# A change to a kernel

A Trainium2 kernel in raw Bass. Each change is traced through the code before it is run; then its result is given, and at the end why.

## The inputs

From the reference program:

~~~python
D_MODEL = 1024
BATCH = 1
SEQ = 256
DEPTH = 2
N_MIXERS = 2
N_HEADS = 8
HEAD_DIM = D_MODEL // N_HEADS
DIFF_HALF = HEAD_DIM // 2
MOBA_BLOCK = 256
MOBA_TOPK = 3
Q_BLOCK = 128
D_FF = -(-8 * D_MODEL // (3 * 256)) * 256
N_BUCKETS = 32
MAX_EXACT = N_BUCKETS // 2
MAX_DISTANCE = 2048
N_MOBA_LAYERS = (DEPTH + 1) // 2
N_DIFF_LAYERS = DEPTH // 2
RMS_EPS = 1e-6
NEG_INF = -1e30
DEPTH_2 = 1
N_MIXERS_2 = 3
CONF_CONV_WIDTH = 31
POOL_WINDOWS = (2, 4, 8, 16)
POOL_GROUPS = len(POOL_WINDOWS)
POOL_GROUP_DIM = D_MODEL // POOL_GROUPS
SHORT_CONV_WIDTH = 3
FFN_CONV_WIDTH = 3
D_FF_2 = 2816
LN_EPS = 1e-5
N_A = (DEPTH_2 + N_MIXERS_2 - 1) // N_MIXERS_2
N_B = (DEPTH_2 + N_MIXERS_2 - 2) // N_MIXERS_2
N_C = (DEPTH_2 + N_MIXERS_2 - 3) // N_MIXERS_2
_drawn_inputs = setup_inputs
def setup_inputs(seed=0):
    out = dict(first_inputs(seed))
    for name, value in second_inputs(seed + 1).items():
        if name != "x":
            out[name + "_2"] = value
    return out
def setup_inputs(seed=0):
    import zlib
    import numpy as np
    out = dict(_drawn_inputs(seed))
    spreads = {}
    factors = {'mod_b_2': 2.814,
     'norm_pre_mix_2': 5.671,
     'norm_post_mix_2': 6.04,
     'norm_pre_ffn_2': 4.676,
     'norm_post_ffn_2': 6.213,
     'a_pw1_b_2': 8.0,
     'a_dw_b_2': 7.641,
     'a_ln_g_2': 5.156,
     'a_ln_b_2': 8.0,
     'a_pw2_b_2': 8.0,
     'f_dw_b_2': 8.0}
    for name, (base, spread) in spreads.items():
        noise = np.random.default_rng([zlib.crc32(name.encode()), seed]).standard_normal(out[name].shape)
        drawn = base * np.exp(spread * noise) if base else spread * noise
        out[name] = __import__('jax').numpy.asarray(drawn.astype(out[name].dtype))
    for name, factor in factors.items():
        out[name] = (out[name] * factor).astype(out[name].dtype)
    return out
~~~

## The kernel

This version passes the check below. Parts that the changes do not touch are left out, as marked.

~~~python
from contextlib import ExitStack
import concourse.bass as bass
from concourse import mybir
F32 = mybir.dt.float32
F32R = mybir.dt.float32r
ALU = mybir.AluOpType
ACT = mybir.ActivationFunctionType
AX = mybir.AxisListType
P = 128
S = 256
D = 1024
H = 8
KT = D // P
TT = S // P
FT = 22
FF = FT * P
CONV = 31
NP = 13
EPS, LN_EPS = 1e-6, 1e-5
LAMBDA_INIT = 0.8 - 0.6 * 0.7408182206817179
REL = 384
BLK = 512
NBLK = 6 * D // BLK
FIRST = 2 * D // BLK
FIRST_Q = (1, 1, 1, 1)
PADW = S + CONV - 1
LAST = 5
HEAD_QUARTERS = (0, 0, 1, 5, 9, 13, 17, 21, 24)
NORM, PW1B, DWB, LNG, LNB, SUB = 0, 48, 64, 72, 80, 88
FDW, ADW = 89, 89 + 8 * FT
COLS = ADW + CONV * KT
PAR_ROWS = (16, 89, 4 * FT, 4 * FT, 16 * KT, 15 * KT)
USE = {0: (0, 0, 0, 0), 1: (4, 4, 4, 4), 2: (15, 15, 15, 4), 3: (19, 19, 19, 8),
       4: (30, 30, 30, 8), 5: (34, 34, 32, 10)}
ROWS = {0: 0, 1: 8, 2: 30, 3: 38, 5: 60}
STEPS = {1: 0, 3: 22, 4: 44, 5: 52}
HEADS = {0: 0, 2: 8}
GATE_BANK = {0: 1, 1: 0, 2: 2, 3: 0, 4: 0, 5: 0}
NI_A, NI_F, NI_C = H // 2, FT // 2, KT // 2
def build(nc, x, c, rel_bias, ada_w, ada_b, norm_g, moba_w_qkv, moba_w_o, diff_w_qkv, diff_w_o,
# ... lines 41 to 44 left out
    with ExitStack() as ctx:
        def sb(name, shape, dt=F32):
            return ctx.enter_context(nc.sbuf_tensor(name, shape, dt))
        def sem(name):
            return ctx.enter_context(nc.semaphore(name))
        rel_small = nc.dram_tensor("rel_small", (H, REL), F32, kind="Internal").ap()
# ... lines 51 to 58 left out
        h_lo = sb("h_lo", [P, KT, S], F32R)
        head_bias = sb("head_bias", [P, H, REL])
        Ga = sb("Ga", [P, D])
        Gf = sb("Gf", [P, D])
# ... lines 63 to 74 left out
        Y = ctx.enter_context(nc.psum_tensor("Y", [P, 4, 512], F32))
        work = ctx.enter_context(nc.psum_tensor("work", [P, 4, 512], F32))
# ... lines 77 to 93 left out
        ln_diag = mix[:, 576:576 + S].rearrange("p (t n) -> p t n", t=TT)
        convT = head_bias[:, :, 0:S]
        tap_hi = head_bias[:, :, S:S + CONV]
        tap_lo = head_bias[:, :, S + 32:S + 32 + CONV]
        tap_parts = head_bias[:, :, S:S + 64].rearrange("p t (w c) -> p t w c", w=2)[:, :, :, 0:NP]
        part = xs[:, :, 576:576 + S]
        ln_squares = [xs[:, r // 2, (r % 2) * 2 * S:(r % 2 + 1) * 2 * S].rearrange("p (k n) -> p k n", k=2)
# ... lines 101 to 103 left out
        bias0 = prow[32:32 + 2 * KT, 0, :]
        onehot = mix[0:32, 6 * P:6 * P + REL]
        relrow = mix[0:H, 6 * P + REL:6 * P + 2 * REL]
        par_bank = [Y[:, 3, 0:PAR_ROWS[0]]]
        for bank, g0, g1 in ((1, 1, 4), (2, 4, 6)):
# ... lines 109 to 111 left out
        def x_parts(s, k0, k1):
            if s == 0 and k0 == 4:
                return Y[:, 2, :].rearrange("p (k n) -> p k n", k=2)
            banks, at = ((work, 0), (Y, 0), (Y, 2), (work, 2))[k0 // 2]
            at += k0 % 2
            return banks[:, at:at + k1 - k0, 0:S]
        def x_bank(s, k):
            return x_parts(s, k - k % 2, k - k % 2 + 2)[:, k % 2, :]
        def h_parts_before(s):
            return 5 * s
        mod_bank = {s: Y[:, 3, :] if s == 0 else work[:, 3, :] for s in range(6)}
        ssx, rsx = small[:, 0:2], small[:, 4:6]
        msy, rsy = small[:, 8:10], small[:, 10:12]
        ssy = sb("ssy", [P, 2 * TT])
        mhalf, eps2 = small[:, 12:13], small[:, 13:14]
        mmax, mneg = small[:, 14:18], small[:, 18:22]
        msum, mrec = small[:, 22:26], small[:, 26:30]
        lrec = small[:, 30:32]
        sso, mso, rso = small[:, 32:34], small[:, 34:36], small[:, 36:38]
        subg = small[:, 38:39]
        lamv, lame, lamf = small[:, 40:42], small[:, 42:44], small[:, 44:46]
        lneps, ln_ms, ln_rs = small[:, 48:49], small[:, 50:52], small[:, 52:54]
        ld = [sem(f"unit_loaded{u}") for u in range(8)]
        hi = [sem(f"unit_hi{u}") for u in range(8)]
        lo = [sem(f"unit_lo{u}") for u in range(8)]
        used = [sem(f"unit_multiplied{u}") for u in range(8)]
        ada_ld = [sem(f"ada_loaded{k}") for k in range(4)]
        odd_ld = [sem(f"first_odd_loaded{k}") for k in range(4)]
        gemv, first_mm, bias0_loaded = sem("gemv_steps"), sem("first_quarters_multiplied"), sem("first_bias_loaded")
        acc_zero, acc_bias = sem("acc_zero"), [sem(f"acc_bias{n}") for n in range(1, 7)]
        c_loaded, par_loaded, x_loaded = sem("c_loaded"), sem("par_loaded"), sem("x_loaded")
        rel_loaded, rel_mm, rel_row = sem("rel_loaded"), sem("rel_mm"), sem("rel_row")
        rel_stored, bias_loaded = sem("rel_stored"), sem("bias_loaded")
        lam_loaded, lam_seq, lam_exp = sem("lam_loaded"), sem("lam_seq"), sem("lam_exp")
        b2_loaded, gain_loaded = sem("b2_loaded"), sem("gain_loaded")
        id_zero, consts = sem("id_zero"), sem("consts")
        par_T, cols_ready, csil_ready = sem("par_T"), sem("cols_ready"), sem("csil_ready")
        ssx_done, rsx_done = sem("ssx_done"), sem("rsx_done")
        ssy_done, msy_done, rsy_done = sem("ssy_done"), sem("msy_done"), sem("rsy_done")
        xs_ready = sem("xs_ready")
        hT, h32v, h32a, hhi, hlo = sem("hT"), sem("h32v"), sem("h32a"), sem("h_hi_done"), sem("h_lo_done")
        x_ready, y_done, y_tmp = sem("x_ready"), sem("y_done"), sem("y_tmp")
        mod_cols, mod_cols_used = sem("mod_cols"), sem("mod_cols_used")
        mod_ga, mod_gf = sem("mod_ga"), sem("mod_gf")
        mod_ga_used, mod_gf_used = sem("mod_ga_used"), sem("mod_gf_used")
        gate_done, act_done = sem("gate_done"), sem("act_done")
        ahi, alo = sem("a_hi_done"), sem("a_lo_done")
        taps_ready = sem("taps_ready")
        cv_g0, cv_g, cv_u, cv_seq = sem("cv_g0"), sem("cv_g"), sem("cv_u"), sem("cv_seq")
        q_ev, k_ev, s_mm, sb_done, mx_done = sem("q_ev"), sem("k_ev"), sem("s_mm"), sem("sb_done"), sem("mx_done")
        ng_done, ex_done, rc_done = sem("ng_done"), sem("ex_done"), sem("rc_done")
        p_done, pT_mm, pT_ev = sem("p_done"), sem("pT_mm"), sem("pT_ev")
        pv_mm, v_ev = sem("pv_mm"), sem("v_ev")
        ocp, oss, oms, ors = sem("ocp"), sem("oss"), sem("oms"), sem("ors")
        osn, oT_mm, dif_seq = sem("osn"), sem("oT_mm"), sem("dif_seq")
        pad_zero, tap_seq, conv_done = sem("pad_zero"), sem("tap_seq"), sem("conv_done")
        thi, tlo = sem("taps_hi_done"), sem("taps_lo_done")
        uhi, ulo = sem("u_hi_done"), sem("u_lo_done")
        diag_done, diag_used, part_done = sem("diag_done"), sem("diag_multiplied"), sem("part_done")
        mean_mm, d_done = sem("mean_mm"), sem("d_done")
# ... lines 172 to 176 left out
        def need(eng, s, v):
            if not (isinstance(v, int) and v <= 0):
                eng.wait_ge(s, v)
        def sweep(eng, peel, n, s, body):
            for i in range(peel):
                body(i, True)
            end = n - 1 if s % 2 else n
            if end - peel > 1:
                with eng.Fori(peel, end) as i:
                    body(i, True)
            elif end > peel:
                body(peel, True)
            if s % 2:
                body(n - 1, s < LAST)
        def first_raw(b, k):
            return ada_raw[:, k, :, :] if b % 2 == 0 else raw[:, 4 + k, :].rearrange("p (k n) -> p k n", k=2)
        def first_ld(b, k):
            return ada_ld[k] if b % 2 == 0 else odd_ld[k]
# ... lines 195 to 201 left out
        def _(sp):
            def load(u, n, src):
                need(sp, hi[u], n)
                need(sp, lo[u], n)
                dst = raw[:, u, :]
                if len(src.shape) == 3:
                    dst = dst.rearrange("p (k n) -> p k n", k=KT)
                sp.dma_start(dst, src).then_inc(ld[u], 16)
            def col_unit(w, at):
                return w[:, bass.ds(at, P)].rearrange("(k p) n -> p k n", p=P)
            def row_unit(w, at):
                return w[bass.ds(at, P), :]
            def unit(s, p, i, j):
                at = i * (2 * P) + j * P
                if s in (0, 2):
                    src = col_unit(qkv_w[s][0], at + p * D) if p < 3 else row_unit(o_w[s][0], at)
                elif s == 4:
                    src = col_unit(a_pw1_w_2[0], at + p * D)
                else:
                    src = col_unit(in_w[s], at + p * FF) if p < 2 else row_unit(out_w[s], at)
                load(2 * p + j, i + USE[s][p], src)
            def pw2_pair(r, p, n):
                for j in range(2):
                    load(2 * p + j, n, row_unit(a_pw2_w_2[0], (2 * r + j) * P))
            def ada_quarters(layer, b, ks):
                m8 = (b + NBLK * layer) * 8
                for k in ks:
                    need(sp, gemv, m8 + (2 * k - 6))
                    sp.dma_start(ada_raw[:, k, :, :],
                                 ada[layer][k * 2 * P:(k + 1) * 2 * P, bass.ds(b * BLK, BLK)]
                                 .rearrange("(k p) n -> p k n", p=P)).then_inc(ada_ld[k], 16)
            def first_block(b):
                for k in range(4):
                    if b > 1 and k == 0:
                        sp.wait_ge(first_mm, b - 1)
                    if b > 1:
                        sp.wait_ge(gemv, 8 * (b - 2) + 2 * k + 2)
                    sp.dma_start(first_raw(b, k),
                                 ada[0][k * 2 * P:(k + 1) * 2 * P, b * BLK:(b + 1) * BLK]
                                 .rearrange("(k p) n -> p k n", p=P)).then_inc(first_ld(b, k), 16)
            def ada_block(layer, b):
                ada_quarters(layer, b, range(4))
            def units(s, slots, i, j):
                for p in slots:
                    unit(s, p, i, j)
# ... lines 247 to 249 left out
            units(0, (0, 1), 0, 1)
            sp.wait_ge(first_mm, FIRST)
            sp.wait_ge(gemv, 8 * FIRST)
            units(0, (2,), 0, 1)
            units(0, (2,), 0, 0)
# ... lines 255 to 325 left out
        def _(pool):
            def row(src):
                return bass.AP(src.tensor, src.offset, [[0, P], [1, D]])
            def acc_init(n, layer, lo_c, hi_c):
                for at in range(lo_c, hi_c, D):
                    pool.memset(acc[:, at:at + D], 0.0).then_inc(acc_zero, 1)
                pool.wait_ge(acc_zero, 6 * ((n - 1) // 2) + hi_c // D - FIRST * BLK // D)
                bias = ada_b[layer:layer + 1, lo_c:hi_c] if layer < 2 else mod_b_2[0:1, lo_c:hi_c]
                pool.dma_start(acc[0:1, lo_c:hi_c], bias).then_inc(acc_bias[n - 1], 16)
            def gains(layer):
                need(pool, x_ready, 4 * layer)
                post = ((norm_g[layer, 1], norm_g[layer, 3]) if layer < 2
                        else (norm_post_mix_2[0], norm_post_ffn_2[0]))
                for g, src in zip((Ga, Gf), post):
                    pool.dma_start(g[:], row(src)).then_inc(gain_loaded, 16)
                if layer == 2:
                    pool.dma_start(b2row, a_pw2_b_2[0:1, :]).then_inc(b2_loaded, 16)
            def rstd_y(s, t):
                c = slice(t, t + 1)
                pool.wait_ge(msy_done, 2 * s + t + 1)
                pool.tensor_tensor(rsy[:, c], msy[:, c], mhalf, ALU.pow).then_inc(rsy_done, 1)
            pool.memset(ident[:], 0.0).then_inc(id_zero, 1)
            pool.wait_ge(id_zero, 1)
            pool.affine_select(out=ident[:], in_=ident[:], compare_op=ALU.not_equal, fill=1.0, base=0,
                               pattern=[[-1, P]], channel_multiplier=1).then_inc(consts, 1)
            pool.memset(ones[:], 1.0).then_inc(consts, 1)
            pool.memset(mhalf, -0.5).then_inc(consts, 1)
            pool.memset(eps2, 2 * EPS).then_inc(consts, 1)
            pool.memset(xt_eps[:, :, D:D + 1], (D * EPS) ** 0.5).then_inc(consts, 1)
            pool.memset(lneps, LN_EPS).then_inc(consts, 1)
            acc_init(2, 0, 2 * D, 6 * D)
            pool.wait_ge(consts, 6)
            for s in range(LAST + 1):
                for t in range(TT):
                    pool.wait_ge(ssx_done, 2 * s + t + 1)
                    pool.tensor_tensor(rsx[:, t:t + 1], ssx[:, t:t + 1], mhalf, ALU.pow).then_inc(rsx_done, 1)
                if s in (2, 4):
                    pool.wait_ge(mod_gf, s // 2)
                    pool.wait_ge(hlo, h_parts_before(s + 1))
                    acc_init(s + 2, s // 2, 5 * D, 6 * D)
                    gains(s // 2)
                elif s in (1, 3):
                    pool.wait_ge(mod_ga, s // 2 + 1)
                    pool.wait_ge(mod_cols, s + 1)
                    pool.wait_ge(hlo, h_parts_before(s + 1))
                    acc_init(s + 2, s // 2 + 1, 0, 5 * D)
                if s == 0:
                    pool.wait_ge(rel_row, 1)
                    pool.dma_start(rel_small, relrow).then_inc(rel_stored, 16)
                    pool.wait_ge(rel_stored, 16)
                    pool.wait_ge(ld[3], 16)
                    for lo_c, hi_c in ((0, 2 * P), (2 * P, 3 * P)):
                        src = bass.AP(rel_small.tensor, rel_small.offset + 1, [[1, P], [REL, H], [1, hi_c - lo_c]])
                        pool.dma_start(head_bias[:, :, lo_c:hi_c], src).then_inc(bias_loaded, 16)
                    gains(0)
                if s == 2:
                    def head_rstd(i):
                        for at in range(2 * TT):
                            t = at % TT
                            pool.wait_ge(oss, i * 4 + at + 1)
                            pool.tensor_tensor(mso[:, t:t + 1], sso[:, t:t + 1], eps2, ALU.add).then_inc(oms, 1)
                            pool.wait_ge(oms, i * 4 + at + 1)
                            pool.tensor_tensor(rso[:, t:t + 1], mso[:, t:t + 1], mhalf, ALU.pow)\
                                .then_inc(ors, 1)
                    with pool.Fori(0, NI_A) as i:
                        head_rstd(i)
                if s == 4:
                    pool.wait_ge(lms_done, 1)
                    pool.tensor_tensor(ln_rs, ln_ms, mhalf.broadcast_to([P, TT]), ALU.pow).then_inc(lrs_done, 1)
                for t in range(TT):
                    rstd_y(s, t)
        @block.tensor
        def _(pe):
            def col_product(dst, u, n, early=None, before=None):
                pe.wait_ge(lo[u], n + 1)
                for k in range(KT):
                    if early is not None and (k % 2 == 0 or k == 1):
                        pe.wait_ge(hlo, h_parts_before(early) + (1, 2, 3, 0, 4, 0, 5)[k])
                    ws = slice(k * P, (k + 1) * P)
                    for m, (w, h) in enumerate(((whi, h_hi), (whi, h_lo), (wlo, h_hi))):
                        mm = pe.matmul(dst, w[:, u, ws], h[:, k, :], start=(k == 0 and m == 0),
                                       stop=(k == KT - 1 and m == 2))
                        if before is not None and k == 0 and m == 0:
                            mm.then_inc(before, 1)
                mm.then_inc(used[u], 1)
# ... lines 411 to 427 left out
            def row_product(a_h, a_l, u, n, first=False, end=False, half_way=None):
                row_tile(a_h, a_l, u, n, 0, first, end)
                if half_way:
                    half_way()
                row_tile(a_h, a_l, u, n, 1, first, end)
            def mod_columns(s, layer, b0):
                for b in range(b0, b0 + 2 * D // BLK):
                    pe.wait_ge(gemv, 8 * (NBLK * layer + b + 1))
                    for n in range(BLK // P):
                        m, at = (b - b0) * (BLK // P) + n, b * BLK + n * P
                        mm = pe.matmul(mod_bank[s][:, m:m + 1], acc[:, at:at + P], ones[:, 0:1], start=True, stop=True)
                mm.then_inc(mod_cols, 1)
            def mod_first(layer):
                pe.wait_ge(mod_gf_used, layer)
                mod_columns(2 * layer, layer, 0)
            def mod_gate_half(base, bank, f):
                return pe.matmul(work[:, bank + f, :], ones[:], acc[:, base + f * BLK:base + (f + 1) * BLK],
                                 start=True, stop=True)
            def mod_gate(base, bank, done):
                mod_gate_half(base, bank, 0)
                mod_gate_half(base, bank, 1).then_inc(done, 1)
            def mod_gate_a(layer):
                pe.wait_ge(gemv, 8 * (NBLK * layer + 6))
                mod_gate(2 * D, GATE_BANK[2 * layer], mod_ga)
            def mod_next(layer):
                pe.wait_ge(mod_ga_used, layer + 1)
                mod_columns(2 * layer + 1, layer, 3 * D // BLK)
            def mod_gate_f(layer):
                pe.wait_ge(gemv, 8 * NBLK * (layer + 1))
                mod_gate(5 * D, GATE_BANK[2 * layer + 1], mod_gf)
            def pre_norm(s):
                if s % 2:
                    pe.wait_ge(mod_ga_used, s // 2 + 1)
                need(pe, x_ready, 2 * s)
                for t in range(TT):
                    pe.wait_ge(xs_ready, 2 * s + t + 1)
                    for k in range(KT):
                        if s and t == 0 and k == KT - 1:
                            pe.wait_ge(mod_cols_used, s + 1)
                        mm = pe.transpose(x_bank(s, k)[:, t * P:(t + 1) * P], xs[:, t, k * P:(k + 1) * P], ident[:])
                        if t == TT - 1:
                            mm.then_inc(hT, 1)
            def first_columns(b):
                pe.wait_ge(first_ld(b, 0), 16 * (b // 2 + 1))
                for n in range(BLK // P):
                    m = b * (BLK // P) + n
                    for q in range(FIRST_Q[b]):
                        mm = pe.matmul(mod_bank[0][:, m:m + 1], first_raw(b, 0)[:, q, n * P:(n + 1) * P],
                                       csil[:, q:q + 1], start=False, stop=False)
                mm.then_inc(first_mm, 1)
            def first_sums(b):
                pe.wait_ge(gemv, 8 * (b + 1))
                for n in range(BLK // P):
                    m, at = b * (BLK // P) + n, b * BLK + n * P
                    mm = pe.matmul(mod_bank[0][:, m:m + 1], acc[:, at:at + P], ones[:, 0:1], start=False, stop=(m == 2 * KT - 1))
                if b == FIRST - 1:
                    mm.then_inc(mod_cols, 1)
            def par_columns(g):
                rows = PAR_ROWS[g]
                pe.transpose(par_bank[g], prow[0:rows, g, :], ident[0:rows, 0:rows]).then_inc(par_T, 1)
# ... lines 488 to 490 left out
            pe.wait_ge(csil_ready, 1)
            pe.wait_ge(bias0_loaded, 16)
            pe.matmul(mod_bank[0][:, 0:2 * KT], bias0, ident[32:32 + 2 * KT, 32:32 + 2 * KT], start=True, stop=False)
            first_columns(0)
            first_columns(1)
            first_sums(0)
            pe.wait_ge(rel_loaded, 48)
            pe.matmul(Y[0:H, 0, 0:REL], relt[:], onehot, start=True, stop=True).then_inc(rel_mm, 1)
            pe.wait_ge(par_loaded, 16 * 16)
            for g in range(1, len(PAR_ROWS)):
# ... lines 501 to 509 left out
            def attention(s):
                hb, rb, nb, nb3 = HEADS[s], ROWS[s], USE[s][0], USE[s][3]
                def head_out_T(T, n):
                    pe.wait_ge(osn, (T - hb) * 2 + 2)
                    pe.wait_ge(v_ev, n)
                    for t in range(TT):
                        mm = pe.transpose(work[:, 1, S + t * P:S + (t + 1) * P], osc[:, t * P:(t + 1) * P], ident[:])
                    mm.then_inc(oT_mm, 1)
                def probs_T(T, more=True):
                    pe.wait_ge(p_done, T * 2 + 2)
                    pe.wait_ge(q_ev, (T + 2 if more else T + 1))
                    for m in range(3):
                        mm = pe.transpose(work[:, 0, m * P:(m + 1) * P], pr[:, 0, m * P:(m + 1) * P], ident[:])
                    mm.then_inc(pT_mm, 1)
# ... lines 524 to 567 left out
                def w_o(i, j, first=False, end=False, half_way=None):
                    pe.wait_ge(alo, i * 2 + (rb + j + 1))
                    row_product(a_hi[:, j, :], a_lo[:, j, :], 6 + j, i + nb3, first, end, half_way)
                lag = 2 if s == 0 else 3
                def step(i, j):
                    n = i * 2 + j
                    T = n + hb
# ... lines 575 to 595 left out
                T = hb + H
# ... lines 597 to 603 left out
                else:
# ... lines 605 to 607 left out
                    pe.wait_ge(sb_done, 2 * H + HEADS[2])
                    pe.wait_ge(gemv, 8 * (NBLK + 6))
                    mod_gate_half(2 * D, GATE_BANK[2], 0)
                    head_values(NI_A - 1, 1)
# ... lines 612 to 619 left out
                def down(i, j, first=False):
                    pe.wait_ge(alo, i * 2 + (rb + j + 1))
                    row_product(a_hi[:, j, :], a_lo[:, j, :], 4 + j, i + nb2, first)
                def last_down(j, t):
                    pe.wait_ge(alo, rb + FT - 1 + j)
                    row_tile(a_hi[:, j, :], a_lo[:, j, :], 4 + j, NI_F - 1 + nb2, t, end=bool(j))
# ... lines 626 to 659 left out
            def conformer():
                nb, fb = USE[4][0], STEPS[4]
                def conv(i, j):
                    T = i * 2 + j
                    pe.wait_ge(ulo, T + 1)
                    need(pe, conv_done, T - 1)
                    for m in range(NP):
                        pe.wait_ge(diag_done, T * NP + (m + 1))
                        for n, (w, u) in enumerate(((0, u_hi), (0, u_lo), (1, u_hi))):
                            mm = pe.matmul(Y[:, j, 0:S], diag[w][:, m, :], u[:, j, m:m + S],
                                           start=(m == 0 and n == 0), stop=(m == NP - 1 and n == 2))
                        mm.then_inc(diag_used, 1)
                def mean_sum(t, first=False, end=False):
                    pe.wait_ge(conv_done, t + 1)
                    mm = pe.matmul(Y[:, 2, 0:S], ones[:], convT[:, bass.ds(t, 1), :].rearrange("p a n -> p (a n)"),
                                   start=first, stop=end)
                    if end:
                        mm.then_inc(mean_mm, 1)
# ... lines 678 to 692 left out
                def both(i, more):
                    step(i, 0)
                    step(i, 1)
# ... lines 696 to 744 left out
        def _(act):
            def prep(u, n):
                act.wait_ge(ld[u], n * 16 + 16)
                need(act, used[u], n)
                act.activation(whi[:, u, :], raw[:, u, :], ACT.Copy).then_inc(hi[u], 1)
            def pre_stats(s):
                if s == 0:
                    act.wait_ge(consts, 6)
                for t in range(TT):
                    if s == 0:
                        act.wait_ge(x_loaded, 32)
                    else:
                        act.wait_ge(x_ready, 2 * (s - 1) + t + 1)
                    act.activation(xs_pad[:, t, :], xt_eps[:, t, :], ACT.Square, scale=D ** -0.5,
                                   accum_out=ssx[:, t:t + 1]).then_inc(ssx_done, 1)
            def params(dst, src, s):
                act.dma_start(dst, src).then_inc(s, 16)
            def rows(src):
                return src.rearrange("a (r p) -> (a r) p", p=P)
            params(prow[0:8, 0, :], rows(c), c_loaded)
            params(prow[8:16, 0, :], rows(c_2), c_loaded)
            for t in range(TT):
                params(xt[:, t, :], x[0, t * P:(t + 1) * P, :], x_loaded)
            params(bias0, rows(ada_b[0:1, 0:2 * D]), bias0_loaded)
            params(relt[:], rel_bias, rel_loaded)
            params(onehot, bucket_onehot, rel_loaded)
# ... lines 771 to 775 left out
            at = 0
            for src in pre:
                r = src.shape[1] // P
                params(prow[at:at + r, 1, :], rows(src), par_loaded)
# ... lines 780 to 802 left out
                def scaled(k):
                    act.wait_ge(hT, KT * s + k + 1)
                    bank = x_bank(s, k)
                    act.activation(bank, bank, ACT.Identity, scale=colA[:, k:k + 1],
                                   bias=colB[:, k:k + 1]).then_inc(h32a, 1)
                def high(k0, k1, by_v, by_a):
                    need(act, h32v, h_parts_before(s) + by_v)
                    need(act, h32a, 3 * s + by_a)
                    act.activation(h_hi[:, k0:k1, :], x_parts(s, k0, k1), ACT.Copy).then_inc(hhi, 1)
# ... lines 812 to 821 left out
            def post_norm(s, u, n):
                for t in range(TT):
                    for f in range(2):
                        b = 2 * t + f
                        if b < 3:
                            act.wait_ge(y_done, 3 * s + b + 1)
                        else:
                            act.wait_ge(used[u], n + 1)
                        act.activation(xs[:, t, f * 512:(f + 1) * 512], Y[:, b, :], ACT.Square, scale=D ** -0.5,
                                       accum_out=ssy[:, b:b + 1]).then_inc(ssy_done, 1)
            def attention(s):
                hb, rb, nb, nb3 = HEADS[s], ROWS[s], USE[s][0], USE[s][3]
                ne = 2 if s == 0 else 4
                def probs_T(T):
                    act.wait_ge(pT_mm, T + 1)
                    need(act, pv_mm, T)
                    act.activation(pT, work[:, 0, 0:3 * P], ACT.Copy).then_inc(pT_ev, 1)
                def out_hi(i, j):
                    if s == 0:
                        act.wait_ge(pv_mm, i * 2 + (hb + j + 1))
                        src, by = work[:, 3, 0:S], 1.0
                    else:
                        act.wait_ge(oT_mm, i * 2 + (j + 1))
                        src, by = work[:, 1, S:2 * S], subg
                    need(act, used[6 + j], i + nb3)
                    act.activation(a_hi[:, j, :], src, ACT.Copy, scale=by).then_inc(ahi, 1)
                def squares(T):
                    act.wait_ge(ocp, T - hb + 1)
                    for t in range(TT):
                        need(act, oT_mm, T - hb)
                        act.activation(osc[:, t * P:(t + 1) * P], oraw[:, t * P:(t + 1) * P], ACT.Square,
                                       scale=0.125, accum_out=sso[:, t:t + 1]).then_inc(oss, 1)
                def step(i, j):
                    n = i * 2 + j
                    T = n + hb
# ... lines 857 to 896 left out
                T = hb + H
# ... lines 898 to 904 left out
            def gated(s):
                rb, fb, nb, nb2 = ROWS[s], STEPS[s], USE[s][0], USE[s][2]
                gate = gate_of[s]
                def step(i, j, more):
                    start = isinstance(i, int) and i == 0
                    F = i * 2 + (fb + j)
# ... lines 911 to 935 left out
                def both(i, more):
                    step(i, 0, more)
                    step(i, 1, more)
                sweep(act, 1, NI_F, s, both)
            def conformer():
# ... lines 941 to 947 left out
                def step(i, j, more):
                    start = isinstance(i, int) and i == 0
                    T = i * 2 + j
                    F = T + fb
# ... lines 952 to 971 left out
                def both(i, more):
                    step(i, 0, more)
                    step(i, 1, more)
# ... lines 975 to 1023 left out
        def _(dve):
            def prep(u, n):
                dve.wait_ge(hi[u], n + 1)
                dve.tensor_tensor(wlo[:, u, :], raw[:, u, :], whi[:, u, :].bitcast(F32),
                                  ALU.subtract).then_inc(lo[u], 1)
            def gemv_step(layer, b, q):
                k, m = q // 2, b + NBLK * layer
                if q % 2 == 0:
                    dve.wait_ge(ada_ld[k], (m - FIRST // 2) * 16 + 16)
                if q:
                    dve.wait_ge(gemv, m * 8 + q)
                at = acc[:, bass.ds(b * BLK, BLK)]
                ccol = (8 if layer == 2 else 0) + q
                dve.scalar_tensor_tensor(at, ada_raw[:, k, q % 2, :], csil[:, ccol:ccol + 1], at,
                                         ALU.mult, ALU.add).then_inc(gemv, 1)
            def first_step(b, q):
                q0 = FIRST_Q[b]
                if q % 2 == 0 or q == q0:
                    dve.wait_ge(first_ld(b, q // 2), 16 * (b // 2 + 1))
                at, w = acc[:, b * BLK:(b + 1) * BLK], first_raw(b, q // 2)[:, q % 2, :]
                if q == q0:
                    dve.tensor_scalar(at, w, csil[:, q:q + 1], None, ALU.mult).then_inc(gemv, 1 + q0)
                else:
                    dve.wait_ge(gemv, b * 8 + q)
                    dve.scalar_tensor_tensor(at, w, csil[:, q:q + 1], at, ALU.mult, ALU.add).then_inc(gemv, 1)
            def gemv_start(n):
                dve.wait_ge(acc_bias[n - 1], 16)
            def columns(s):
                dve.wait_ge(mod_cols, s + 1)
                dve.wait_ge(cols_ready, 2)
                dve.scalar_tensor_tensor(colA[:], mod_bank[s][:, KT:2 * KT], 1.0,
                                         cols[:, NORM + KT * s:NORM + KT * (s + 1)], ALU.add, ALU.mult)
                dve.tensor_copy(colB[:], mod_bank[s][:, 0:KT]).then_inc(mod_cols_used, 1)
# ... lines 1057 to 1067 left out
                def scaled(k):
                    dve.wait_ge(hT, KT * s + k + 1)
                    bank = x_bank(s, k)
                    dve.tensor_scalar(bank, bank, colA[:, k:k + 1], colB[:, k:k + 1], ALU.mult,
                                      ALU.add).then_inc(h32v, 1)
                def low(k0, k1, n):
                    dve.wait_ge(hhi, h_parts_before(s) + n)
                    dve.tensor_tensor(h_lo[:, k0:k1, :], x_parts(s, k0, k1), h_hi[:, k0:k1, :].bitcast(F32),
                                      ALU.subtract).then_inc(hlo, 1)
# ... lines 1077 to 1087 left out
            for b in range(FIRST):
                for q in range(FIRST_Q[b], KT):
                    first_step(b, q)
                if b == 1:
                    dve.wait_ge(rel_mm, 1)
                    dve.tensor_tensor(relrow, Y[0:H, 0, 0:REL], relrow, ALU.add).then_inc(rel_row, 1)
            prep(0, 0)
            def gate_a(s):
                dve.wait_ge(mod_ga, s // 2 + 1)
                dve.wait_ge(gain_loaded, 32 * (s // 2 + 1))
                b = GATE_BANK[s]
                dve.tensor_tensor(Ga[:], work[:, b:b + 2, :].rearrange("p a b -> p (a b)"), Ga[:],
                                  ALU.mult).then_inc(mod_ga_used, 1)
            def gate_f(s):
                dve.wait_ge(mod_gf, s // 2 + 1)
                b = GATE_BANK[s]
                dve.tensor_tensor(Gf[:], work[:, b:b + 2, :].rearrange("p a b -> p (a b)"), Gf[:],
                                  ALU.mult).then_inc(mod_gf_used, 1)
# ... lines 1106 to 1123 left out
            def attention(s):
                hb, rb, nb, nb3 = HEADS[s], ROWS[s], USE[s][0], USE[s][3]
                def out_lo(i, j):
                    R = i * 2 + (rb + j)
                    dve.wait_ge(ahi, R + 1)
                    high = a_hi[:, j, :].bitcast(F32)
                    if s == 0:
                        dve.tensor_tensor(a_lo[:, j, :], work[:, 3, 0:S], high, ALU.subtract).then_inc(alo, 1)
                    else:
                        dve.scalar_tensor_tensor(a_lo[:, j, :], work[:, 1, S:2 * S], subg, high, ALU.mult,
                                                 ALU.subtract).then_inc(alo, 1)
                def copy_out(T):
                    dve.wait_ge(pv_mm, T + 1)
                    dve.tensor_copy(oraw, work[:, 1, 0:S]).then_inc(ocp, 1)
                def norm_out(T):
                    for t in range(TT):
                        dve.wait_ge(ors, (T - hb) * 2 + (t + 1))
                        dve.wait_ge(ocp, T - hb + 1)
                        dve.tensor_scalar(osc[:, t * P:(t + 1) * P], oraw[:, t * P:(t + 1) * P],
                                          rso[:, t:t + 1], None, ALU.mult).then_inc(osn, 1)
                def softmax(T, h, biased, between):
                    ng = 1 if s == 0 else 2
                    n1 = (T - hb) * ng + (0 if s == 0 else HEADS[2])
                    dve.wait_ge(s_mm, T + 1)
                    need(dve, pT_mm, T)
                    for g in range(ng):
                        dve.scalar_tensor_tensor(pr[:, g, ::-1], work[:, 2 + g, 3 * P - 1::-1], scale_of[s],
                                                 head_bias[:, bass.ds(h, 1), :].rearrange("p a n -> p (a n)"),
                                                 ALU.mult, ALU.add).then_inc(sb_done, 1)
                    if biased:
                        biased()
                    dve.wait_ge(sb_done, n1 + ng)
                    for q, (a, b) in enumerate(((0, P), (P, 3 * P))):
                        dve.tensor_reduce(mmax[:, q * ng:(q + 1) * ng], pr[:, 0:ng, a:b], AX.X,
                                          ALU.max).then_inc(mx_done, 1)
                    dve.wait_ge(mx_done, T * 2 + 2)
                    dve.tensor_scalar(mneg[:, 0:2 * ng], mmax[:, 0:2 * ng], -1.0, None,
                                      ALU.mult).then_inc(ng_done, 1)
                    between()
                    n2 = (T - hb) * (2 * ng) + (0 if s == 0 else 2 * HEADS[2])
                    dve.wait_ge(ex_done, n2 + 2 * ng)
                    dve.reciprocal(mrec[:, 0:2 * ng], msum[:, 0:2 * ng]).then_inc(rc_done, 1)
                    dve.wait_ge(rc_done, T + 1)
                    if s == 0:
                        for q, (a, b) in enumerate(((0, P), (P, 3 * P))):
                            dve.tensor_scalar(pr[:, 0, a:b], pr[:, 0, a:b], mrec[:, q:q + 1], None,
                                              ALU.mult).then_inc(p_done, 1)
                        return
                    n3 = (T - hb) * 3
                    dve.tensor_scalar(lrec, mrec.rearrange("p (q g) -> p q g", g=2)[:, :, 1], lamf[:, 0:1], None,
                                      ALU.mult).then_inc(dif_seq, 1)
                    dve.wait_ge(dif_seq, n3 + 1)
                    for q, (a, b) in enumerate(((0, P), (P, 3 * P))):
                        dve.tensor_scalar(pr[:, 1, a:b], pr[:, 1, a:b], lrec[:, q:q + 1], None,
                                          ALU.mult).then_inc(dif_seq, 1)
                    for q, (a, b) in enumerate(((0, P), (P, 3 * P))):
                        dve.wait_ge(dif_seq, n3 + 2 + q)
                        dve.scalar_tensor_tensor(pr[:, 0, a:b], pr[:, 0, a:b], mrec[:, 2 * q:2 * q + 1],
                                                 pr[:, 1, a:b], ALU.mult, ALU.subtract).then_inc(p_done, 1)
                def first_attention_step(i, j):
                    n = i * 2 + j
                    last = n == H - 1
                    def sums(m0, m1):
                        for m in range(m0, m1):
                            gemv_step(0, FIRST + m // KT, m % KT)
                    def between():
                        if n:
                            out_lo((n - 1) // 2, 1 - j)
                        if not last:
                            prep(j, i + (nb + 1))
                            prep(2 + j, i + (nb + 1))
                    m0, m1 = 2 * HEAD_QUARTERS[n], 2 * HEAD_QUARTERS[n + 1]
                    ahead = m0 + (m1 - m0) // 2 if n > 1 else m0
                    sums(m0, ahead)
                    softmax(n + hb, n, None, between)
                    prep(6 + j, i + nb3)
                    if not last:
                        sums(ahead, m1)
                        prep(4 + j, i + (nb + 1))
                def second_attention_step(i, j):
                    n = i * 2 + j
                    T = n + hb
                    last = n == H - 1
                    def between():
                        if not last:
                            if n == 2:
                                prep(6, nb3)
                            prep(j, i + (nb + 1))
                            if n != 1:
                                prep(2 + j, i + (nb + 1))
                        if n:
                            norm_out(T - 1)
                    if n > 2:
                        out_lo(i - 1, j)
                    if n == 2:
                        copy_out(T - 1)
                    softmax(T, n, (lambda: copy_out(T - 1)) if n and n != 2 else None, between)
                    if n == 1:
                        prep(2 + j, i + (nb + 1))
                        out_lo(0, 0)
                        prep(4 + j, i + (nb + 1))
                        return
# ... lines 1226 to 1239 left out
                T = hb + H
# ... lines 1241 to 1254 left out
            def lam_and_gain():
                dve.wait_ge(lam_loaded, 16)
                lam = lam_in.rearrange("p (a b n) -> p a b n", a=2, b=2)
                dve.tensor_tensor(lam_pr.rearrange("p (a n) -> p a n", a=2), lam[:, :, 0, :], lam[:, :, 1, :],
                                  ALU.mult).then_inc(lam_seq, 1)
                dve.wait_ge(lam_seq, 1)
                dve.tensor_reduce(lamv, lam_pr.rearrange("p (a n) -> p a n", a=2), AX.X, ALU.add).then_inc(lam_seq, 1)
                dve.wait_ge(lam_exp, 1)
                dve.tensor_tensor(lamf[:, 1:2], lame[:, 0:1], lame[:, 1:2], ALU.subtract).then_inc(lam_seq, 1)
                dve.wait_ge(lam_seq, 3)
                dve.tensor_scalar(lamf[:, 0:1], lamf[:, 1:2], LAMBDA_INIT, None, ALU.add).then_inc(lam_seq, 1)
                dve.tensor_scalar(subg, cols[:, SUB:SUB + 1], (1.0 - LAMBDA_INIT) * 2 ** 0.5, None, ALU.mult).then_inc(lam_seq, 1)
                dve.wait_ge(lam_seq, 5)
            def gated(s):
# ... lines 1269 to 1271 left out
                def step(i, j, more):
                    start = isinstance(i, int) and i == 0
                    t1 = i * 2 + (j + 1)
                    F = i * 2 + (fb + j)
                    def sums(q):
                        if s == 5:
                            if isinstance(i, int) and 1 <= i <= 4 and q % 2 == 0:
                                gemv_step(2, NBLK - 2 + (i - 1) // 2, (i - 1) % 2 * 4 + 2 * j + q // 2)
                        elif isinstance(i, int) and i < 2:
                            gemv_step(s // 2, NBLK - 2 + i, 4 * j + q)
                        else:
                            gemv_step(s // 2 + 1, i - 2, 4 * j + q)
                    def low():
                        dve.wait_ge(ahi, i * 2 + (rb + j + 1))
                        dve.wait_ge(act_done, F + 1)
                        dve.tensor_tensor(a_lo[:, j, :], act32[:, j, :], a_hi[:, j, :].bitcast(F32),
                                          ALU.subtract).then_inc(alo, 1)
                    last = isinstance(i, int) and i == NI_F - 1 and j == 1
                    if s == 5:
                        dve.tensor_scalar(taps[:, j, 0:8].rearrange("p (a g t) -> p a g t", a=4, g=2),
                                          fdw[:, :, :, bass.ds(i * 2 + j, 1)], 1.0, None,
                                          ALU.mult).then_inc(taps_ready, 1)
                    late_sums = s < 5 and start and j == 0
# ... lines 1295 to 1353 left out
                def both(i, more):
                    step(i, 0, more)
                    step(i, 1, more)
                    if isinstance(i, int) and i == 1 and s < 5:
                        gemv_start(s + 2)
# ... lines 1359 to 1361 left out
            def conformer():
# ... lines 1363 to 1371 left out
                def combine(i, j):
                    T = i * 2 + j
                    dve.wait_ge(diag_used, T * NP + NP)
                    dve.wait_ge(part_done, T + 1)
                    dve.tensor_tensor(convT[:, bass.ds(T, 1), :].rearrange("p a n -> p (a n)"),
                                      Y[:, j, 0:S], part[:, j, :], ALU.add).then_inc(conv_done, 1)
                def channel_taps(T, j):
                    dve.tensor_scalar(taps[:, j, 0:CONV].rearrange("p (c t) -> p c t", t=1),
                                      adw[:, :, bass.ds(T, 1)], 1.0, None, ALU.mult).then_inc(taps_ready, 1)
                    dve.tensor_scalar(taps[:, j, CONV:CONV + 3].rearrange("p (c t) -> p c t", t=1),
                                      bias[:, :, bass.ds(T, 1)], 1.0, None, ALU.mult).then_inc(taps_ready, 1)
                    need(dve, diag_done, T * NP - NP)
                    dve.tensor_scalar(taps[:, j, 36:36 + 2 * NP].rearrange("p (t w c) -> p t w c", t=1, w=2),
                                      tap_parts[:, bass.ds(T, 1), :, :], 1.0, None, ALU.mult).then_inc(taps_ready, 1)
                def step(i, j, more):
                    start = isinstance(i, int) and i == 0
                    last = isinstance(i, int) and i == NI_C - 1
                    T = i * 2 + j
                    F = T + fb
# ... lines 1391 to 1426 left out
                def both(i, more):
                    step(i, 0, more)
                    step(i, 1, more)
# ... lines 1430 to 1453 left out
                def scale_group(n):
                    hs = slice(groups[n][0], groups[n][-1] + 1)
                    rows = len(groups[n])
                    dve.tensor_tensor(convT[:, hs, :], convT[:, hs, :],
                                      work[:, 3, 0:S].unsqueeze(1).broadcast_to([P, rows, S]),
                                      ALU.mult).then_inc(z_done, 1)
                def low_group(n):
                    hs = slice(groups[n][0], groups[n][-1] + 1)
                    dve.wait_ge(p_hi, n + 1)
                    dve.tensor_tensor(h_lo[:, hs, :], convT[:, hs, :], h_hi[:, hs, :].bitcast(F32),
                                      ALU.subtract).then_inc(p_lo, 1)
# ... lines 1465 to 1469 left out
                low_group(1)
                scale_group(4)
                low_group(2)
                prep(7, USE[4][3])
                low_group(3)
                low_group(4)
                prep(3, NI_C + nb)
                gate_a(4)
                for p in (2, 3):
                    for j in range(2):
                        prep(2 * p + j, USE[4][p] + 1)
                for q in range(KT):
                    gemv_step(2, NBLK - 3, q)
            for s in range(LAST + 1):
                pre_norm(s)
                if s == 0:
                    for u in (2, 1, 3):
                        prep(u, 0)
                if s in (1, 3):
                    prep(1, USE[s][0])
                    prep(3, USE[s][1])
                    prep(5, USE[s][2])
                else:
                    for j in range(2):
                        prep(4 + j, USE[s][2])
                if s in (0, 2):
                    if s == 0:
                        dve.wait_ge(bias_loaded, 32)
                        gemv_start(2)
                    else:
                        lam_and_gain()
                    attention(s)
                    post_norm(s)
                elif s == 4:
                    conformer()
                    post_norm(s)
                else:
                    gated(s)
                    post_norm(s)
def relative_constants():
    import math
    import numpy as np
    buckets, exact, far = 32, 16, 2048
    rel = np.arange(REL) - (REL - S)
    n = np.maximum(rel, 0)
    nf = np.maximum(n, 1).astype(np.float32)
    large = exact + (np.log(nf / np.float32(exact)) / np.float32(math.log(far / exact))
                     * np.float32(buckets - exact)).astype(np.int32)
    bucket = np.where(n < exact, n, np.minimum(large, buckets - 1))
    onehot = ((np.arange(buckets)[:, None] == bucket[None, :]) & (rel >= 0)).astype(np.float32)
    fill = np.broadcast_to(np.where(rel >= 0, 0.0, -1e30).astype(np.float32), (H, REL))
    return np.ascontiguousarray(onehot), np.ascontiguousarray(fill)
_INS = ["x", "c", "rel_bias", "ada_w", "ada_b", "norm_g", "moba_w_qkv", "moba_w_o", "diff_w_qkv",
        "diff_w_o", "diff_lambda", "diff_subln_g", "ffn_w_in", "ffn_w_out", "c_2", "mod_w_2", "mod_b_2",
        "norm_pre_mix_2", "norm_post_mix_2", "norm_pre_ffn_2", "norm_post_ffn_2", "a_pw1_w_2",
        "a_pw1_b_2", "a_dw_w_2", "a_dw_b_2", "a_ln_g_2", "a_ln_b_2", "a_pw2_w_2", "a_pw2_b_2",
        "f_up_w_2", "f_dw_w_2", "f_dw_b_2", "f_down_w_2"]
def kernel(**inputs):
# ... lines 1528 to 1534 left out
    for name, a in given.items():
        arrays[f"in_{name}"] = a
        args.append(nc.dram_tensor(f"in_{name}", a.shape, mybir.dt.from_np(a.dtype), kind="ExternalInput").ap())
    out = nc.dram_tensor("out", (1, S, D), F32, kind="ExternalOutput").ap()
# ... lines 1539 to 1542 left out
~~~

## The check

Each version is built for the chip and then run in the instruction-level simulator with its race detector on. The run must end, and the outputs must be finite and agree with the reference within bounds. A version can fail by a data race, a semaphore race, a deadlock, NaN or inf, wrong values, a read of memory that it has not written, or a refusal by the build. The simulator fills memory that was never written with NaN and refuses most reads of bytes that still belong to an earlier tile.

## Change 1, to the kernel above

~~~diff
--- before.py
+++ after.py
@@ -373,10 +373,13 @@
                     pool.wait_ge(rel_row, 1)
                     pool.dma_start(rel_small, relrow).then_inc(rel_stored, 16)
                     pool.wait_ge(rel_stored, 16)
-                    pool.wait_ge(ld[3], 16)
-                    for lo_c, hi_c in ((0, 2 * P), (2 * P, 3 * P)):
-                        src = bass.AP(rel_small.tensor, rel_small.offset + 1, [[1, P], [REL, H], [1, hi_c - lo_c]])
-                        pool.dma_start(head_bias[:, :, lo_c:hi_c], src).then_inc(bias_loaded, 16)
+                    for h0, h1 in ((0, 1), (1, H)):
+                        if h0:
+                            pool.wait_ge(ld[3], 16)
+                        for lo_c, hi_c in ((0, 2 * P), (2 * P, 3 * P)):
+                            src = bass.AP(rel_small.tensor, rel_small.offset + h0 * REL + 1,
+                                          [[1, P], [REL, h1 - h0], [1, hi_c - lo_c]])
+                            pool.dma_start(head_bias[:, h0:h1, lo_c:hi_c], src).then_inc(bias_loaded, 16)
                     gains(0)
                 if s == 2:
                     def head_rstd(i):
@@ -1195,6 +1198,8 @@
                     m0, m1 = 2 * HEAD_QUARTERS[n], 2 * HEAD_QUARTERS[n + 1]
                     ahead = m0 + (m1 - m0) // 2 if n > 1 else m0
                     sums(m0, ahead)
+                    if n < 2:
+                        dve.wait_ge(bias_loaded, 32 * (n + 1))
                     softmax(n + hb, n, None, between)
                     prep(6 + j, i + nb3)
                     if not last:
@@ -1494,7 +1499,6 @@
                         prep(4 + j, USE[s][2])
                 if s in (0, 2):
                     if s == 0:
-                        dve.wait_ge(bias_loaded, 32)
                         gemv_start(2)
                     else:
                         lam_and_gain()
~~~

### Trace

1. The diff, hunk by hunk.
   - Pool, `s == 0`: the two DMAs into `head_bias[:, :, lo_c:hi_c]` become four, heads 0:1 and then 1:8. `pool.wait_ge(ld[3], 16)` now stands only before the second pair. All four increment `bias_loaded` by 16.
   - Vector, `first_attention_step`: for `n < 2` it adds a wait on `bias_loaded` for `32 * (n + 1)` ahead of `softmax`.
   - Vector, main loop: the `bias_loaded` wait for 32 before `gemv_start(2)` is removed.

2. Shapes and addresses of the new DMAs. `rel_small` has 8 * 384 = 3072 elements.
   - For `h0 = 0` the source is offset 1 with `[[1,128],[384,1],[1,256]]`. Its largest index is 1 + 127 + 255 = 383, inside row 0. The destination `head_bias[:, 0:1, 0:256]` is [128, 1, 256], which matches.
   - For `h0 = 1` the offset is 385 with 7 rows. The largest index is 385 + 127 + 6*384 + 255 = 3071, the last element of the tensor.
   - The chunk at columns 256:384 has width 128 and also starts at `+1`, as the old code did, so head by head the same values land in the same columns.
   - The four destinations are disjoint and together cover [128, 8, 384]. The partitions come from dim 0 on the SBUF side. Addresses close.

3. Does the source exist when the first pair starts? `relrow` is stored to `rel_small` with `rel_stored` +16, and Pool waits for 16 before the loop. That is the full count of the single store, so its data has landed. `ld[3]` concerns `raw[:, 3, :]`, which neither `rel_small` nor `head_bias` names. The printed alias views of `head_bias` (`convT`, `tap_hi`, `tap_lo`, `tap_parts`) belong to the stage `s == 4`. No printed line shows `ld[3]` protecting these bytes, so issuing head 0 earlier closes.

4. Who reads `head_bias` in stage 0, and which wait covers each read? `softmax(n + hb, n, None, between)` reads `head_bias[:, bass.ds(h, 1), :]` with h = n.
   - n = 0 reads head 0 after the wait for 32.
   - n = 1 reads head 1 after the wait for 64.
   - n = 2 to 7 follow on the same queue, after the wait for 64 has passed.
   - `HEAD_QUARTERS[n]` needs a Python integer, so `if n < 2` is decided at build time. The calls themselves are in left-out lines of attention.
   - `gemv_start(2)` waits on `acc_bias[1]` and does not read `head_bias`.
   The reads of `head_bias` that the removed wait covered therefore now have a wait before them. Whether each count is sufficient remains open.

5. The count at n = 1. All increments ever made to `bias_loaded` are 4 * 16 = 64. Reaching 64 needs every one of the four DMAs complete, so heads 1 to 7 are loaded whatever order they finish in. This wait is unambiguous.

6. The count at n = 0. Call the DMAs A (head 0, columns 0:256), B (head 0, columns 256:384), C (heads 1:8, columns 0:256) and E (heads 1:8, columns 256:384). The wait for 32 is meant to say that A and B are done. Can C or E contribute to that 32?
   - Pool issues A and B, waits for `ld[3]` >= 16, then issues C and E. It never waits on `bias_loaded` between the pairs.
   - If C and E are in flight beside A and B, partial increments such as 12 from A, 10 from B and 10 from C already make 32 with A and B both unfinished.
   - The Trainium skill, in its DMA page, describes this: a DMA's increment of 16 is made of single increments from engines that finish independently, and when two DMAs in flight share one semaphore, a wait for the earlier one's count can be met by the later one's completions. It also says that DMAs through one queue are not ordered in completion.

7. Does `ld[3]` put C and E after A and B, or after the Vector wait? Unit 3 is loaded by `units(0, (0, 1), 0, 1)` on the sync queue. That gives `unit(0, 1, 0, 1)`, so `load(3, 0 + USE[0][1] = 0, src)`, and `need` with 0 emits no wait. This load depends on neither A, B nor `bias_loaded`. It stands before `sp.wait_ge(first_mm, FIRST)` and may have completed before `rel_stored` reaches 16. In that case Pool goes straight through and all four DMAs are in flight together. A late `ld[3]` would only give A and B time; it would not wait for them.

8. Could another edge make the Vector wait at n = 0 come before C is issued? C would need to depend on something Vector does after that wait.
   - Pool's waits before C are `rsx_done` work for stage 0 (fed by `ssx_done` from Activation), `rel_row`, `rel_stored` and `ld[3]`.
   - `rel_row` is incremented by Vector in the `b == 1` trip of the first block, long before attention.
   - Vector meanwhile runs `for u in (2, 1, 3): prep(u, 0)`, and `prep(3, 0)` waits for `hi[3]`, which Activation raises only after `ld[3]`. So Vector reaches the n = 0 wait when C may already have been issued.
   The printed edges lean the wrong way: C's permission, `ld[3]`, is met before the wait is even reached.

9. Was the old code exposed to this? It had two DMAs of 16 and a wait for 32, the whole of what the semaphore ever received, so no subset could meet it. `x_loaded` (two DMAs, 32) and `rel_loaded` (three, 48) are also awaited at their full sum, and `acc_bias` has one semaphore per load. The intermediate threshold is new with this change.

10. Other places, briefly. Pool's `gains(0)` still follows the loop, and `gain_loaded` is untouched. The extra descriptors add no SBUF space. The new Vector wait at n = 0 follows `sums(m0, ahead)` with `ahead = m0`, which issues nothing for n < 2. For a deadlock, A and B depend on no attention work, and C and E depend only on `ld[3]`, so 32 and 64 are both reached. No cycle appears.

11. Weighing. Values, addresses, coverage of reads and progress close. The fault is the wait for 32 on a semaphore that receives four unordered increments of 16, with nothing ordering the later two after the wait. Its consequence would be a read of head 0's bias before A or B has landed, but the ambiguity of the wait itself is present on the printed edges whichever DMA is faster. The forecast is that the detector reports a semaphore race on `bias_loaded`. A data race on `head_bias` is the second candidate from the same cause.

Verdict before the run: it fails with a semaphore race (chance of passing: 10 in 100).

### Result

The version failed with a semaphore race.

~~~text
SemaphoreRace: DVE (I-7088) waits for semaphore $157 bias_loaded >= 32, which can be met by Pool (I-1047) (incremented it to 16), Pool (I-1048) (incremented it to 32) and also by Pool (I-1050) (incremented it to 48), Pool (I-1051) (incremented it to 64): on hardware the wait may pass after either.
~~~

## Trying a fix

Step 6 found it: Vector's `bias_loaded` >= 32 counts I-1047 and I-1048, the head 0 pair, while I-1050 and I-1051, heads 1 to 7, can fill it. Pool must order the second pair after 32; one wait there needs no new semaphore.

~~~diff
--- before.py
+++ after.py
@@ -377,4 +377,5 @@
                         if h0:
                             pool.wait_ge(ld[3], 16)
+                            pool.wait_ge(bias_loaded, 32)
                         for lo_c, hi_c in ((0, 2 * P), (2 * P, 3 * P)):
                             src = bass.AP(rel_small.tensor, rel_small.offset + h0 * REL + 1,
~~~

Before the second pair is issued, only the head 0 pair can raise `bias_loaded`, so 32 means both have landed. The later increments come after those counted, and 64 remains the full sum. Pool's new wait needs only its own two DMAs, so it adds no cycle. A remaining risk is an ordering in left-out lines that the removed early wait supplied; the printed lines show none. Chance of passing: 91 in 100.

The patched version passed the check.

The patched version passed, so the race is gone in the simulator; it was not run on a chip. The patch cures the fault but adds more order than needed: the second pair, and `gains(0)` behind it, now wait for the head 0 loads, giving up their overlap. "Pool must order the second pair after 32" is too strong: a semaphore per pair would also do. No other place to mend is printed.

## Why change 1 failed

A wait for part of a semaphore's sum of DMA increments names its increments only where the rest are ordered after the wait or after the increments counted. `ld[3]` gave neither order. The message shows the ambiguity, and the Trainium skill's page "DMA: Bandwidth & Descriptors" supports it. Before the change the wait asked for the full sum.

A chip could be harmed too: by that page, `softmax` might read stale bytes. How often it would do so was not measured.

The trace in hindsight. The trace's forecast was right. Steps 6 and 7 decided it: the later pair can fill the count, and `ld[3]` does not order the pairs. Step 8's "Pool's waits before C are" lists too few: `id_zero`, `acc_zero` and `consts` are also awaited earlier on Pool, though none depends on Vector's wait. Step 10's "C and E depend only on `ld[3]`" is also too narrow: they stand behind `rel_row` and `rel_stored` as well, which need no attention work either, so its finding of no deadlock holds. Step 9's "`rel_loaded` (three, 48)" rests partly on left-out lines: two such DMAs are printed, and so is the wait for 48. Step 7 also had unseen sync-queue lines ahead of `units(0, (0, 1), 0, 1)`. The message's last count of 64 agrees with step 5.

To carry over. When one batch of DMAs on a semaphore is split so that a consumer waits for only the first part, check that the increments of the later DMAs are ordered after that wait or after the increments it counts; if they are ordered after neither, a threshold below the full sum does not identify which data has landed.
